# A change to a kernel

A Trainium2 kernel in raw Bass. Each change is traced through the code before it is run; then its result is given, and at the end why.

## The inputs

From the reference program:

~~~python
D_MODEL = 1024
BATCH = 1
SEQ = 512
DEPTH = 1
DEC_BATCH = 8
DEC_SEQ = 1
PAST_LEN = 4096
PAGE_SIZE = 128
N_META = 16
MIX_WIDTH = D_MODEL
SSM_WIDTH = MIX_WIDTH // 2
CONV_WIDTH = MIX_WIDTH - SSM_WIDTH
SSM_GROUP_CH = 16
SSM_GROUPS = SSM_WIDTH // SSM_GROUP_CH
SSM_STATE = 64
CONV_HEADS = 8
CONV_HEAD_DIM = CONV_WIDTH // CONV_HEADS
CONV_K = 3
N_EXPERTS = 32
TOP_K = 4
D_FF = D_MODEL
SWIGLU_LIMIT = 7.0
SWIGLU_ALPHA = 1.702
MOE_BLOCK = 128
EPS = 1e-5
DT_MIN = 1e-3
DT_MAX = 1e-1
kernel_name = "hymba_s5_shortconv_moe_step"
~~~

The reference program's inputs, by name, type and shape:

~~~text
x_prompt: float32 [1, 512, 1024]
x_sample: float32 [8, 1, 1024]
state_ssm_re: float32 [1, 8, 32, 64]
state_ssm_im: float32 [1, 8, 32, 64]
state_conv: float32 [1, 8, 2, 512]
meta_tokens: float32 [16, 1024]
norm_mix: float32 [1, 1024]
w_in: float32 [1, 1024, 2048]
ssm_a_re: float32 [1, 32, 64]
ssm_a_im: float32 [1, 32, 64]
ssm_log_dt: float32 [1, 32]
ssm_b_re: float32 [1, 32, 64, 16]
ssm_b_im: float32 [1, 32, 64, 16]
ssm_c_re: float32 [1, 32, 16, 64]
ssm_c_im: float32 [1, 32, 16, 64]
ssm_d: float32 [1, 512]
w_glu: float32 [1, 512, 512]
b_glu: float32 [1, 512]
conv_w: float32 [1, 3, 512]
norm_out_ssm: float32 [1, 512]
norm_out_conv: float32 [1, 512]
w_out: float32 [1, 1024, 1024]
norm_ffn: float32 [1, 1024]
w_router: float32 [1, 1024, 32]
b_router: float32 [1, 32]
w_gate_up: float32 [1, 32, 1024, 2048]
b_gate_up: float32 [1, 32, 2048]
w_down: float32 [1, 32, 1024, 1024]
b_down: float32 [1, 32, 1024]
norm_final: float32 [1024]
~~~

## The kernel

This version passes the check below. Parts that the changes do not touch are left out, as marked.

~~~python
import math
from contextlib import ExitStack
import concourse.bass as bass
from concourse import mybir
F32 = mybir.dt.float32
F32R = mybir.dt.float32r
BF16 = mybir.dt.bfloat16
I32 = mybir.dt.int32
U32 = mybir.dt.uint32
ALU = mybir.AluOpType
ACT = mybir.ActivationFunctionType
AX_X = mybir.AxisListType.X
P = 128
D = 1024
KD = D // P
NMETA, SEQ, NDEC = 16, 512, 8
NPROMPT = NMETA + SEQ
TOK = NPROMPT + NDEC
# ... lines 19 to 21 left out
MT = W // P
GROUPS, GCH, NS = 32, 16, 64
GP = GROUPS // 2
# ... lines 25 to 29 left out
E = 32
# ... lines 31 to 33 left out
LIMIT = 7.0
ALPHA = 1.702
# ... lines 36 to 52 stand in the diff
NOVER = TOK * TOPK // Q_SLOTS + 1
Q_TILES = TOK // Q_SLOTS + 1
# ... lines 55 to 57 left out
SLOTS = 6
MISS = 4096.0
# ... lines 60 to 71 left out
def hybrid_step(nc, a, out):
    scratch = {
        "u": nc.dram_tensor("u_shuffle", [W, CH, YC], F32).ap(),
        "hf": nc.dram_tensor("ffn_in", [TOK, D], F32).ap(),
        "acc": nc.dram_tensor("token_sums", [TOK, D], F32).ap(),
        "bias": nc.dram_tensor("bias_rows", [E, 4, 3, 512], BF16).ap(),
    }
    with ExitStack() as ctx:
        def sb(stack, name, shape, dt=F32):
            return stack.enter_context(nc.sbuf_tensor(name, shape, dt))
        def sem(name):
            return ctx.enter_context(nc.semaphore(name))
        bank = [ctx.enter_context(nc.psum_tensor(f"bank{i}", [P, 512], F32)) for i in range(8)]
        keep = {
            "x": sb(ctx, "x", [P, NT, D]),
            "ident": sb(ctx, "ident", [P, P]),
            "ones": sb(ctx, "ones_col", [P, 1]),
            "conv_ss": sb(ctx, "conv_ss", [P, NT]),
            "pcol": sb(ctx, "pcol", [P, PC]),
                "ring_lo": sb(ctx, "ring_lo", [P, 16, 1024]),
        }
        with ExitStack() as st:
# ... lines 94 to 100 left out
            with ExitStack() as s2:
# ... lines 102 to 104 left out
                landed = keep["landed"]
                experts(nc, a, out, scratch, s2, sb, sem, bank, keep, mid, tables, landed)
def mixer(nc, a, out, scratch, stack, sb, sem, bank, keep, mid):
    def buf(name, shape, dt=F32):
        return sb(stack, name, shape, dt)
    x, ident = keep["x"], keep["ident"]
# ... lines 111 to 145 left out
    FIRST = ((0, 2), (2, 3), (3, NT))
# ... lines 147 to 172 left out
    NM, CW, NOS, NOC, DS, BG = 0, 8, 20, 24, 28, 32
# ... lines 174 to 180 left out
    x_in = [sem(f"m_x_in{i}") for i in range(NT)]
# ... lines 182 to 632 left out
        def done(ins):
            count[0] += 1
            ins.then_inc(dve_step, 1)
            dve.wait_ge(dve_step, count[0])
# ... lines 637 to 695 left out
        mag, rho, kk, r, hh, h2, sn, vs, t0, t1, cs, er, ei, er2, ei2, nr, den, cr, ci = (sm[:, i, :] for i in range(19))
        are, aim, dre, dim = (par[:, i, :] for i in range(4))
        BIG = 12582912.0
# ... lines 699 to 779 left out
        def wide(v):
            return v.rearrange("p (g t h) -> p g t h", g=GP, t=CH)
# ... lines 782 to 908 left out
def loop_tables(stack, sb):
    return {
        "rank": sb(stack, "rank", [P, NT, E]),
        "slotval": sb(stack, "slotval", [P, NT, E, 2, 3], BF16),
        "iota_s": sb(stack, "iota_s", [P, P]),
        "iota_h": sb(stack, "iota_h", [P, P]),
        "iota_q": sb(stack, "iota_q", [P, P]),
        "one_b": sb(stack, "one_b", [P, 1], BF16),
        "bias": sb(stack, "bias", [P, 512], BF16),
# ... lines 918 to 920 left out
        "spare": sb(stack, "spare", [P, 1]),
        "zero": sb(stack, "zero", [P, 1]),
        "full": sb(stack, "full", [P, 1]),
# ... lines 924 to 933 stand in the diff
        src = a["w_gate_up"][0].rearrange("e (p k) n -> e p k n", p=P)[e, :, 2 * j:2 * j + 2, :]
        dst = keep["ring_lo"][:, 4 * j:4 * j + 4, :].rearrange("p (k u) n -> p k (u n)", k=2)
# ... lines 936 to 940 left out
def bias_load(eng, scratch, tb, e, c):
    return eng.dma_start(tb["bias"][32 * c:32 * c + 3, :], scratch["bias"][e, c])
def bias_load_small(eng, scratch, rows_b, e, c):
    src = scratch["bias"].rearrange("e (f h) r (u n) -> e h u r f n", f=2, u=2)[e, c // 2, c % 2]
    return eng.dma_start(rows_b[32 * c:32 * c + 3, :].rearrange("r (f n) -> r f n", f=2), src)
# ... lines 946 to 949 left out
def router(nc, a, scratch, stack, sb, sem, bank, keep, mid, tb):
    def buf(name, shape, dt=F32):
        return sb(stack, name, shape, dt)
    x, ident = keep["x"], keep["ident"]
    ymix, cmix, w_out = mid["ymix"], mid["cmix"], mid["w_out"]
    xg, onehot = loop_views(mid)[0], loop_views(mid)[1]
    sq = buf("sq", [P, MT, TOK])
    gffn = buf("gffn", [P, D])
    hf = buf("hf", [P, 2, D])
# ... lines 959 to 962 left out
    tri = buf("tri", [P, P], BF16)
    mixv = buf("mixv", [P, 3, 2 * NT])
    row = buf("row", [P, 5, NT])
    lg = buf("lg", [P, NT, E])
    top = buf("top", [P, NT, 8])
# ... lines 968 to 973 stand in the diff
    gate = buf("gate", [P, NT, E])
# ... lines 975 to 982 left out
    tokv = buf("tokv", [P, NT])
# ... lines 984 to 989 stand in the diff
    pos_rank_i = buf("pos_rank_i", [P, NPOS], I32)
    pos_rank = buf("pos_rank", [P, NPOS])
    order_row = buf("order_row", [E, E])
# ... lines 993 to 997 left out
    by_size = buf("by_size", [E, 1])
    at_pos = buf("at_pos", [E, NPOS], BF16)
    cap = buf("cap", [E, 2])
    left_over = buf("left_over", [E, 1])
    tiles_in = buf("tiles_in", [E, Q_TILES])
    extra = buf("extra", [E, 1])
    extra_b = buf("extra_b", [E, 1], BF16)
    before = buf("before", [E, 1])
# ... lines 1006 to 1015 left out
    keep["landed"] = [sem(f"landed{j}") for j in range(LOADS)]
    keep["loop"] = {n: sem("e_" + n) for n in "onehot idx x_in xT_psum x_hi x_lo w_hi w_lo sel_psum bias_used".split()}
    e = keep["loop"]
    keep["rest"] = {"onehot": (s["consts"], 1), "sel_psum": (s["first_psum"], 1), "sel": (s["mix_var"], 1), "row": (s["mix_root"], 1),
                    "idx": (s["wr"], 1), "x_in": (sem("rest_x_in"), 0), "xT": (s["count_psum"], 1), "x_s": (s["xg_clear"], 1),
                    "sums": (s["upto_psum"], 1), "clip": (s["extra"], 1), "sig": (s["tabs"], 1), "h": (s["held"], 1),
                    "hT": (s["rank_psum"], NT), "h_s": (s["exp"], NT), "y_psum": (s["x_var"], NT), "y_sb": (s["x_root"], NT),
                    "stored": (sem("rest_stored"), 0), "used": (s["mask"], NT), "bias": (s["wr_in"], 32)}
# ... lines 1024 to 1027 left out
    bias_in, bias_in0 = keep["spent"]["bias_in"]
    acc_set, acc_set0 = keep["spent"]["acc_set"]
    bdn_in, bdn_in0 = keep["spent"]["bdn_in"]
    keep["bd_added"] = sem("bd_added")
# ... lines 1032 to 1042 stand in the diff
        if q == 0:
            o = 32 * (2 * h + c)
# ... lines 1045 to 1047 left out
    def _(sp):
        sp.dma_start(w_r[:], a["w_router"][0].rearrange("(k p) e -> p k e", p=P)).then_inc(s["wr_in"], 16)
        sp.dma_start(b_r[:], a["b_router"].to_broadcast([P, E])).then_inc(s["wr_in"], 16)
# ... lines 1051 to 1055 left out
        for q, i in enumerate(TILES):
            if q == Q:
                sp.wait_ge(s["mm"], 4 * Q + 3)
                for j in (4, 5):
                    weight_load(sp, a, keep, mid, 0, j).then_inc(keep["landed"][j], 16)
            sp.wait_ge(s["x_new"], 2 * q + 2)
            sp.dma_start(scratch["acc"][i * P:i * P + rows(i), :], x[0:rows(i), i, :]).then_inc(acc_set, 16)
            sp.wait_ge(s["hf"], q + 1)
# ... lines 1064 to 1070 stand in the diff
        sp.wait_ge(e["x_in"], 16)
        for j in range(6, LOADS):
            weight_load(sp, a, keep, mid, 0, j).then_inc(keep["landed"][j], 16)
    @block.gpsimd
    def _(pool):
        g = nc.gpsimd
        steps = [0]
        def done(ins):
            steps[0] += 1
# ... lines 1080 to 1094 stand in the diff
            pool.dma_start(bq[c * E:(c + 1) * E, :], a["b_gate_up"][0][:, c * 512:(c + 1) * 512]).then_inc(s["bias_in"], 16)
        done(g.memset(tb["one_b"][:], 1.0))
        pool.wait_ge(s["bias_in"], 64)
# ... lines 1098 to 1103 left out
        for c in range(4):
            pool.dma_start(scratch["bias"][:, c], bparts[c * E:(c + 1) * E]).then_inc(s["bias_set"], 16)
        pool.wait_ge(s["bias_set"], 16 * 4)
        pool.wait_ge(s["mm"], 4 * NT)
        g.memset(xg, 0.0).then_inc(s["xg_clear"], 1)
        pool.wait_ge(s["xg_clear"], 1)
# ... lines 1110 to 1117 stand in the diff
        def near_rsqrt(out, half, v, signal):
            count[0] += 1
# ... lines 1120 to 1122 left out
        def take_xT(q):
            n = rows(TILES[q])
            act.wait_ge(s["xT_psum"], q + 1)
# ... lines 1126 to 1182 left out
        act.wait_ge(s["hf"], NT)
# ... lines 1184 to 1189 left out
        act.wait_ge(s["gT_psum"], 2)
# ... lines 1191 to 1203 stand in the diff
            i, n = TILES[0], rows(TILES[0])
# ... lines 1205 to 1303 left out
        nc.tensor.transpose(bank[3][:, 0:P], gate4[:, Q].rearrange("p c e -> p (c e)"), ident[:]).then_inc(s["gT_psum"], 1)
# ... lines 1305 to 1313 left out
        for i in range(NT):
            last = nc.tensor.matmul(bank[6][:, 208:214], onehot[:, i, :], tb["slotval"][:, i, 0, :, :].rearrange("p b c -> p (b c)"),
# ... lines 1316 to 1329 stand in the diff
    def _(dve):
        v = nc.vector
        steps = [0]
        def done(ins):
            steps[0] += 1
            ins.then_inc(s["step"], 1)
            dve.wait_ge(s["step"], steps[0])
# ... lines 1337 to 1352 left out
        v.tensor_reduce(fold[:], ident[:].rearrange("p (c e) -> p e c", c=P // E), AX_X, ALU.add)
        dve.wait_ge(s["mix_root"], 1)
        done(newton(mixv[:, 0], mixv[:, 1], mixv[:, 2]))
# ... lines 1356 to 1386 stand in the diff
            dve.wait_ge(s["mm"], 4 * q + 2 * h + 1)
# ... lines 1388 to 1390 left out
        def variance(q):
            i, n = TILES[q], rows(TILES[q])
            dve.wait_ge(s["xsq"], 2 * q + 2)
            v.tensor_scalar(row[0:n, 2, i:i + 1], row[0:n, 0, i:i + 1], row[0:n, 1, i:i + 1], EPS, ALU.add, ALU.add).then_inc(s["x_var"], 1)
# ... lines 1395 to 1406 left out
        def pick_experts(q):
# ... lines 1408 to 1421 left out
                v.tensor_reduce(mask_b[:, i, :], eqk[:], AX_X, ALU.max).then_inc(s["mask"], 1)
# ... lines 1423 to 1429 stand in the diff
            dve.wait_ge(s["mask"], q + 1)
# ... lines 1431 to 1450 left out
        def positions():
# ... lines 1452 to 1454 left out
            done(v.scalar_tensor_tensor(out=key_col[:], in0=bank[6][0:E, 240:241], scalar=float(E), in1=order_col[:], op0=ALU.mult, op1=ALU.add))
            done(v.tensor_scalar(larger[:], key_row[:], key_col[:, 0:1], None, ALU.is_gt))
            done(v.tensor_reduce(by_size[:], larger[:], AX_X, ALU.add))
# ... lines 1458 to 1471 stand in the diff
            v.tensor_copy(tb["pos_i"][:], bank[7][:, 200:200 + NPOS])
            done(v.tensor_copy(before[:], bank[7][0:E, NT * E + 1:NT * E + 2]))
            v.tensor_scalar(begun[:], nth[0:E, 0:NB], before[:, 0:1], None, ALU.is_ge)
            v.tensor_tensor(first_b[:], cap[:, 0:1], before[:], ALU.subtract)
            done(v.tensor_tensor(upto[:], before[:], extra[:], ALU.add))
            v.scalar_tensor_tensor(out=held[:], in0=nth[0:E, 0:NB], scalar=upto[:, 0:1], in1=begun[:], op0=ALU.is_lt, op1=ALU.mult).then_inc(s["held"], 1)
            dve.wait_ge(e["sel_psum"], 1)
            v.tensor_copy(tb["over_i"][:, 0, :], bank[6][:, 256:256 + NB])
# ... lines 1480 to 1494 stand in the diff
        dve.wait_ge(s["wr_in"], 32)
        v.tensor_tensor(w_r[:], w_r[:], keep["pcol"][:, PC_NF:PC_NF + KD].unsqueeze(2).to_broadcast([P, KD, E]), ALU.mult).then_inc(s["wr"], 1)
# ... lines 1497 to 1522 left out
        dve.wait_ge(s["ranked"], NT)
# ... lines 1524 to 1530 stand in the diff
    def buf(name, shape, dt=F32):
# ... lines 1532 to 1543 stand in the diff
    xg, onehot = loop_views(mid)
    yo = yflat[:, D:2 * D]
    g_sb, u_sb, h_sb = (cflat[:, c * 512:(c + 1) * 512] for c in range(3))
    idx_next, zero = tb["idx_next"], tb["zero"]
    sel = buf("sel", [P, 2])
# ... lines 1549 to 1563 left out
    x_in = keep["x_in"]
    t = {n: v[0] for n, v in keep["spent"].items()}
    t0 = {n: v[1] for n, v in keep["spent"].items()}
# ... lines 1567 to 1578 left out
    def raw(j):
        if j < 16:
            k, half = SWEEP[j]
# ... lines 1582 to 1592 stand in the diff
        more = more_blocks(eng) if more is None else more
# ... lines 1594 to 1600 left out
    def expert_at(eng, q):
        return eng.value_load(tb["pos_i"][0:1, bass.ds(q, 1)], min_val=0, max_val=E - 1)
    @block.sync
    def _(sp):
# ... lines 1605 to 1612 left out
        def load_behind_wide(e, q, lq, small=False):
            (bias_rows_small if small else bias_rows)(e, q)
            for j in range(LOADS):
                sp.wait_ge(s["w_lo"], UNITS * lq + (4, 8, 14, 16, 18, 20, 22, 24)[j])
                weight_load(sp, a, keep, mid, e, j).then_inc(landed[j], 16)
        def load_behind_small(e, q, sq, small=False):
            (bias_rows_small if small else bias_rows)(e, q)
            for j in range(LOADS):
                sp.wait_ge(t["s_used"], t0["s_used"] + LOADS * sq + (j + 1))
                weight_load(sp, a, keep, mid, e, j).then_inc(landed[j], 16)
        def load_behind_rest(e, q, lq):
            bias_rows_small(e, q)
            for j in range(LOADS):
                sp.wait_ge(s["w_lo"], UNITS * lq + (4, 8, 14, 16, 18, 20, 22, 24)[j])
                if j % 4 < 3:
                    sp.wait_ge(r["used"], r0["used"] + 3 * (j // 4) + j % 4 + 1)
                else:
# ... lines 1630 to 1637 stand in the diff
            load_behind_wide(expert_at(sp, q + 2), q + 2, i + WIDES[run], not extra)
        with sp.Fori(0, PAIRS[0] - 1) as i:
# ... lines 1640 to 1676 left out
    def _(pool):
        pool.sem_inc(s["y_out"], 1)
        def gather(q, parts=1):
            pool.wait_ge(s["idx"], q + 1)
            pool.sem_inc(t["turns"], 1)
            nc.gpsimd.indirect_dma_start(xg[:, 0:D // parts], None, row_parts["hf", parts],
                                         bass.IndirectOffsetOnAxis(ap=idx_next[:, 0:1].bitcast(U32), axis=0),
                                         bounds_check=parts * TOK - 1, oob_is_err=False).then_inc(s["x_in"], 16)
        def scatter(q, side, parts=1):
            pool.wait_ge(s["y_sb"], q + 1)
            pool.sem_inc(t["turns"], 1)
            nc.gpsimd.indirect_dma_start(row_parts["acc", parts], bass.IndirectOffsetOnAxis(ap=row_cur[:, side:side + 1].bitcast(U32), axis=0),
                                         yo[:, 0:D // parts], None, bounds_check=parts * TOK - 1, oob_is_err=False,
                                         compute_op=ALU.add).then_inc(s["y_stored"], 16)
# ... lines 1691 to 1693 left out
        def gather_rest():
            pool.wait_ge(r["idx"], r0["idx"] + 1)
            pool.sem_inc(t["turns"], 1)
            nc.gpsimd.indirect_dma_start(x_rest, None, row_parts["hf", 4],
                                         bass.IndirectOffsetOnAxis(ap=rest_idx[:, 0:1].bitcast(U32), axis=0),
                                         bounds_check=4 * TOK - 1, oob_is_err=False).then_inc(r["x_in"], 16)
        def scatter_rest():
            pool.wait_ge(r["y_sb"], r0["y_sb"] + 1)
            pool.sem_inc(t["turns"], 1)
            nc.gpsimd.indirect_dma_start(row_parts["acc", 4], bass.IndirectOffsetOnAxis(ap=rest_idx[:, 0:1].bitcast(U32), axis=0),
                                         y_rest, None, bounds_check=4 * TOK - 1, oob_is_err=False,
# ... lines 1705 to 1710 left out
        def add_bias(q):
            i = TILES[q]
            pool.wait_ge(keep["bd_sb"], 2 * (q + 1))
            pool.dma_start(scratch["acc"][i * P:i * P + rows(i), :], keep["x"][0:rows(i), i, :], accum_op=ALU.add).then_inc(keep["bd_added"], 16)
        for q in range(3):
            add_bias(q)
        gather(1)
# ... lines 1718 to 1724 stand in the diff
        def pair(run, i, side, next_parts=2):
            q = RUNS[run] + 2 * i
            gather(q + 1)
            added(q - 1)
            scatter(q, side, 2)
# ... lines 1730 to 1736 stand in the diff
        added(FIRST_EXTRA - 1)
        scatter(FIRST_EXTRA, 0)
# ... lines 1739 to 1772 left out
    def _(act):
        def split(loads, lq, j, first=False):
            if j >= 16 and j % 2 == 0:
                act.wait_ge(landed[j // 2 - 4], 16 * loads)
            elif j < 16 and SWEEP[j][1] == 0 and SWEEP[j][0] % 2 == 0:
                act.wait_ge(landed[SWEEP[j][0] // 2], 16 * loads)
            if not first:
                act.wait_ge(s["w_used"], UNITS * lq + (j + 1 - SLOTS))
            nc.scalar.activation(high(j), raw(j), ACT.Copy).then_inc(s["w_hi"], 1)
# ... lines 1782 to 1807 left out
        def wide(q, side, lq, next_parts, loads):
            for j in range(SLOTS, UNITS):
                if j == 17:
                    gated(q, lq, 0)
                elif j == 20:
                    take_h(q, 0)
                elif j == 21:
                    gated(q, lq, 1)
                elif j == 23:
                    take_h(q, 1)
                split(loads, lq, j)
            if next_parts == 4:
                take_x_quarter(q + 1)
            elif next_parts == 2:
                take_x_small(q + 1)
            else:
                split(loads + 1, lq + 1, 0)
                take_x(q + 1)
                for j in range(1, SLOTS):
                    split(loads + 1, lq + 1, j)
            act.wait_ge(s["w_used"], UNITS * lq + UNITS)
            take_y(q, side, [4, 5], [512, 512])
# ... lines 1830 to 1838 left out
        def wide_with_rest(q, side, lq, loads):
# ... lines 1840 to 1856 left out
            take_y(q, side, [4, 5], [512, 512])
# ... lines 1858 to 1864 stand in the diff
                else:
                    act.wait_ge(t["s_used"], t0["s_used"] + LOADS * sq + 4)
                c = slice(256 * half, 256 * half + 256)
# ... lines 1868 to 1884 stand in the diff
            act.wait_ge(s["hT_psum"], 2 * q + 2)
            nc.scalar.activation(h_s[:, 0:2, :].rearrange("p j t -> p (j t)"), turned[:, 0:256], ACT.Copy).then_inc(s["h_hi"], 2)
        def quarter(q, sq, side=0):
            quarter_hidden(q, sq, bank[5])
            act.wait_ge(t["s_used"], t0["s_used"] + LOADS * sq + LOADS)
# ... lines 1890 to 1904 stand in the diff
        with act.Fori(0, PAIRS[1]) as i:
            pair(1, i, 1)
# ... lines 1907 to 1935 left out
    def _(pe):
# ... lines 1937 to 1976 left out
                last = nc.tensor.matmul(bank[b][:], tb["one_b"][32 * c:32 * c + 3, 0:1].to_broadcast([3, P]),
                                        tb["bias"][32 * c:32 * c + 3, :], start=True, stop=False)
# ... lines 1979 to 1983 left out
                last = nc.tensor.matmul(bank[0][32 * c:32 * c + 32, :], tb["one_b"][32 * c:32 * c + 3, 0:1].to_broadcast([3, 32]),
                                        tb["bias"][32 * c:32 * c + 3, :], start=True, stop=False)
# ... lines 1986 to 1990 left out
                nc.tensor.matmul(bank[7][32 * c:32 * c + 32, :], tb["one_b"][32 * c:32 * c + 3, 0:1].to_broadcast([3, 32]),
                                 bias_rest[32 * c:32 * c + 3, :], start=True, stop=False)
# ... lines 1993 to 1996 left out
                last = nc.tensor.matmul(bank[2 * half][64 * u:64 * u + 64, :], tb["one_b"][32 * c:32 * c + 3, 0:1].to_broadcast([3, 64]),
                                        tb["bias"][32 * c:32 * c + 3, :], start=True, stop=False)
            last.then_inc(s["bias_used"], 1)
        def wide(q, lq, e_next, next_parts):
            pe.wait_ge(s["x_lo"], lq + 1)
            for j in range(UNITS):
                if j == 6:
                    select(e_next, q + 1)
                if j == 14:
                    h_transposes(q, 0)
                if j == 16:
                    pe.wait_ge(s["h_lo"], 2 * lq + 1)
                    pe.wait_ge(s["y_free"], q + 1)
                if j == 18:
                    pe.wait_ge(s["idx"], q + 2)
                    h_transposes(q, 1)
                if j == 20:
                    pe.wait_ge(s["h_lo"], 2 * lq + 2)
                    x_transposes(q + 1, next_parts)
                    {1: set_bias, 2: set_bias_small, 4: set_bias_quarter}[next_parts](q + 1)
                products(lq, j)
# ... lines 2018 to 2111 left out
        def quarter(q, sq, loads, e_next, warm=False):
# ... lines 2113 to 2130 left out
        def small(q, sq, loads, e_next, with_rest=False):
            pe.wait_ge(t["x_s"], t0["x_s"] + sq + 1)
            for k, half in SWEEP:
                if half == 0 and k % 2 == 0:
                    pe.wait_ge(landed[k // 2], 16 * loads)
                if half == 1 and k == 7:
                    pe.wait_ge(s["y_free"], q + 1)
                    small_h_transposes(q, 0)
                small_gate_up(sq, half, k)
                if half == 0 and k == 1:
                    select(e_next, q + 1)
                if with_rest and half == 0 and k == 3:
                    select_rest(e_next)
            pe.wait_ge(s["h_hi"], 2 * q + 1)
            for k in range(KD):
                if k % 2 == 0:
                    pe.wait_ge(landed[4 + k // 2], 16 * loads)
                if k == 3:
                    small_h_transposes(q, 1)
                if k == 4:
                    pe.wait_ge(s["h_hi"], 2 * q + 2)
                    pe.wait_ge(s["idx"], q + 2)
                    x_transposes(q + 1, 1)
                    set_bias(q + 1)
                    if with_rest:
                        rest_x_transposes()
                small_down(k)
# ... lines 2158 to 2170 stand in the diff
        with pe.Fori(0, PAIRS[1]) as i:
            pair(1, i)
# ... lines 2173 to 2186 left out
    def _(dve):
# ... lines 2188 to 2195 left out
            v.tensor_reduce(sel[:], bank[b][:, 0:6].rearrange("p (a c) -> p a c", a=2), AX_X, ALU.add).then_inc(t["sel"], 1)
            dve.wait_ge(t["sel"], t0["sel"] + q + 1)
            if parts > 1:
                v.tensor_scalar(row_f[:], sel[:, 0:1], MISS, tb["spare"][:, 0:1], ALU.add, ALU.min).then_inc(t["row"], 1)
            else:
                v.tensor_scalar(idx_next[:], sel[:, 0:1], MISS, tb["spare"][:, 0:1], ALU.add, ALU.min).then_inc(s["idx"], 1)
        def part_row(sq, parts):
            dve.wait_ge(t["row"], t0["row"] + sq + 1)
            v.tensor_scalar(idx_next[:], row_f[:], float(parts), tb["upper" if parts == 2 else "quarter"][:, 0:1], ALU.mult, ALU.add).then_inc(s["idx"], 1)
# ... lines 2205 to 2208 left out
        def split(lq, j):
            dve.wait_ge(s["w_hi"], UNITS * lq + (j + 1))
            v.tensor_tensor(low(j), raw(j), high(j).bitcast(F32), ALU.subtract).then_inc(s["w_lo"], 1)
# ... lines 2212 to 2235 left out
        def next_slots(q, side, parts, sq, blocks_back=2, b=7):
            if blocks_back == 1:
                dve.wait_ge(s["y_out"], q + 1)
            elif blocks_back == 2:
                dve.wait_ge(s["y_out"], q)
            keep_slots(q, side)
            take_slots(q + 1, parts, b)
            if parts > 1:
                part_row(sq, parts)
        def wide(q, side, lq, e_next, next_parts, next_sq=None, blocks_back=2):
            pick(e_next, zero[:, 0:1], next_parts)
            for j in range(SLOTS, UNITS):
                if j == 11:
                    next_slots(q, side, next_parts, next_sq, blocks_back)
                elif j == 17:
                    swiglu(q, lq, 0)
                elif j == 20:
                    take_h(q, 0)
                elif j == 21:
                    swiglu(q, lq, 1)
                elif j == 23:
                    take_h(q, 1)
                split(lq, j)
            if next_parts == 1:
                split(lq + 1, 0)
                take_x(lq + 1)
                for j in range(1, SLOTS):
                    split(lq + 1, j)
        def rest_slots(e):
            v.scalar_tensor_tensor(out=onehot, in0=tb["rank"][:, :, bass.ds(e, 1)].to_broadcast([P, NT, P]), scalar=tb["full"][:, 0:1],
                                   in1=tb["iota_q"][:].unsqueeze(1).to_broadcast([P, NT, P]),
                                   op0=ALU.subtract, op1=ALU.is_equal).then_inc(r["onehot"], 1)
            dve.wait_ge(r["sel_psum"], r0["sel_psum"] + 1)
            v.tensor_reduce(rest_sel[:], bank[7][:, 8:14].rearrange("p (a c) -> p a c", a=2), AX_X, ALU.add).then_inc(r["sel"], 1)
            dve.wait_ge(r["sel"], r0["sel"] + 1)
# ... lines 2271 to 2279 stand in the diff
            small_swiglu(q, 1)
            split(lq, 0)
            split(lq, 1)
            take_x(lq)
            for j in range(2, SLOTS):
                split(lq, j)
# ... lines 2286 to 2314 left out
        def quarter(q, sq, e_next, base):
            pick(e_next, base, 4)
            quarter_swiglu(q)
            next_slots(q, 0, 4, sq + 1, blocks_back=1)
        def over(b):
# ... lines 2320 to 2334 stand in the diff
        with dve.Fori(0, PAIRS[1]) as i:
            pair(1, i, 1)
# ... lines 2337 to 2349 left out
        def done(ins):
            count[0] += 1
            ins.then_inc(t["step"], 1)
            dve.wait_ge(t["step"], t0["step"] + count[0])
# ... lines 2354 to 2389 left out
~~~

## The check

Each version is built for the chip and then run in the instruction-level simulator with its race detector on. The run must end, and the outputs must be finite and agree with the reference within bounds. A version can fail by a data race, a semaphore race, a deadlock, NaN or inf, wrong values, a read of memory that it has not written, or a refusal by the build. The simulator fills memory that was never written with NaN and refuses most reads of bytes that still belong to an earlier tile.

## Change 1, to the kernel above

~~~diff
--- before.py
+++ after.py
@@ -36,17 +36,17 @@
 GATE_MAX = LIMIT / (1.0 + math.exp(-ALPHA * LIMIT))
 S_SLOTS = P // 2
 Q_SLOTS = P // 4
-PAIRS = (3, 3, 3, 3)
-FIRST_EXTRA = 2 + 2 * PAIRS[0]
+PAIRS = (4, 3, 3, 3)
+FIRST_EXTRA = 2 * PAIRS[0]
 TOP = FIRST_EXTRA + 2 + 2 * PAIRS[1]
 SECOND_EXTRA = TOP + 1 + 2 * PAIRS[2]
 FINAL = SECOND_EXTRA + 2 + 2 * PAIRS[3]
 NPOS = FINAL + 1
-SMALL_RANK = sum(PAIRS) + 5
+SMALL_RANK = sum(PAIRS) + 4
 QUARTER_RANK = E - 2
-RUNS = (2, FIRST_EXTRA + 1, TOP + 1, SECOND_EXTRA + 1)
+RUNS = (0, FIRST_EXTRA + 1, TOP + 1, SECOND_EXTRA + 1)
 SMALLS = (0, PAIRS[0], PAIRS[0] + PAIRS[1] + 1, PAIRS[0] + PAIRS[1] + PAIRS[2] + 1)
-WIDES = (2, PAIRS[0] + 3, PAIRS[0] + PAIRS[1] + 4, PAIRS[0] + PAIRS[1] + PAIRS[2] + 5)
+WIDES = (0, PAIRS[0] + 1, PAIRS[0] + PAIRS[1] + 2, PAIRS[0] + PAIRS[1] + PAIRS[2] + 3)
 TOP_WIDE, BEFORE_TOP = WIDES[2] - 1, SMALLS[2] - 1
 LAST_SMALL = sum(PAIRS) + 2
 REST_AFTER = {0: 0, 1: 1, 4: 2, 5: 3, 8: 4, 9: 5, 10: 6, 11: 7}
@@ -924,10 +924,7 @@
         "upper": sb(stack, "upper", [P, 1]),
         "quarter": sb(stack, "quarter", [P, 1]),
         "idx_next": sb(stack, "idx_next", [P, 1], I32),
-        "x_hi": sb(stack, "x_hi", [P, KD, P], F32R),
-        "x_lo": sb(stack, "x_lo", [P, KD, P], F32R),
-        "w_hi0": sb(stack, "w_hi0", [P, 1, 1024], F32R),
-        "w_lo0": sb(stack, "w_lo0", [P, 1, 1024], F32R),
+        "x_s": sb(stack, "x_s", [P, MT, P]),
     }
 def weight_load(eng, a, keep, mid, e, j):
     if j < 4:
@@ -968,6 +965,7 @@
     topi = buf("topi", [P, NT, 8], U32)
     topf = buf("topf", [P, NT, 8])
     iota_i = buf("iota_i", [P, P], I32)
+    iota_c = buf("iota_c", [P, P])
     eqk = buf("eqk", [P, E, TOPK])
     mask_b = buf("mask_b", [P, NT, E], BF16)
     some = buf("some", [P, E])
@@ -984,6 +982,7 @@
     tok_i = buf("tok_i", [P, NT], I32)
     valid = buf("valid", [P, 1])
     sel0 = buf("sel0", [P, 1])
+    row0 = buf("row0", [P, 1])
     bq = buf("bq", [P, 512])
     bparts = buf("bparts", [P, 3, 512], BF16)
     count = buf("count", [E, 1])
@@ -1032,11 +1031,11 @@
     keep["tiles"] = TILES
     BD_BANK = [1, 2, 3, 4, 5, 0, 1, 2, 3, 5]
     BD_AFTER = {6: 1, 7: 2, 9: 5}
-    XT_BANK = (4, 7)
+    x_small = keep["spent"]["x_s"][0]
+    row_in, row_in0 = keep["spent"]["row"]
     RT = 1.0 / math.sqrt(D)
     NB = NOVER + 1
     BIG = 2.0 ** 20
-    unit0 = keep["ring_lo"][:, :, :].rearrange("p (k u) (f n) -> p k u f n", k=KD, f=2)[:, 0, :, 0, :]
     block = stack.enter_context(nc.Block())
     def w_out_psum(q, h, c):
         n = rows(TILES[q])
@@ -1064,7 +1063,7 @@
             sp.dma_start(scratch["hf"][i * P:i * P + rows(i), :], hf[0:rows(i), q % 2, :]).then_inc(hf_stored[q % 2], 16)
         sp.wait_ge(s["bias_set"], 16 * 4)
         for c in range(4):
-            bias_load(sp, scratch, tb, 0, c).then_inc(bias_in, 16)
+            bias_load_small(sp, scratch, tb["bias"], 0, c).then_inc(bias_in, 16)
         for c in range(2):
             sp.wait_ge(hf_stored[c], 16 * len(range(c, NT, 2)))
         sp.wait_ge(acc_set, acc_set0 + 16 * NT)
@@ -1080,15 +1079,15 @@
             ins.then_inc(s["pool_step"], 1)
             pool.wait_ge(s["pool_step"], steps[0])
         g.iota(iota_i[:], pattern=[[1, P]], base=0, channel_multiplier=0)
-        g.iota(pos_rank_i[:, 0:2], pattern=[[2, 2]], base=0, channel_multiplier=0)
         for run, n in enumerate(PAIRS):
             pairs = pos_rank_i[:, RUNS[run]:RUNS[run] + 2 * n].rearrange("p (i a) -> p a i", a=2)
-            g.iota(pairs[:, 0], pattern=[[1, n]], base=SMALL_RANK + SMALLS[run], channel_multiplier=0)
-            g.iota(pairs[:, 1], pattern=[[1, n]], base=WIDES[run] + 1 - run // 2, channel_multiplier=0)
-        g.iota(pos_rank_i[:, FIRST_EXTRA:FIRST_EXTRA + 1], pattern=[[0, 1]], base=WIDES[1], channel_multiplier=0)
-        g.iota(pos_rank_i[:, TOP - 1:TOP], pattern=[[0, 1]], base=SMALL_RANK + BEFORE_TOP, channel_multiplier=0)
+            g.iota(pairs[:, 0], pattern=[[1, n]], base=SMALL_RANK - 1 + SMALLS[run], channel_multiplier=0)
+            g.iota(pairs[:, 1], pattern=[[1, n]], base=WIDES[run] + 2 - run // 2, channel_multiplier=0)
+        g.iota(pos_rank_i[:, FIRST_EXTRA:FIRST_EXTRA + 1], pattern=[[0, 1]], base=WIDES[1] + 1, channel_multiplier=0)
+        g.iota(pos_rank_i[:, TOP - 1:TOP], pattern=[[0, 1]], base=SMALL_RANK - 1 + BEFORE_TOP, channel_multiplier=0)
         g.iota(pos_rank_i[:, TOP:TOP + 1], pattern=[[0, 1]], base=1, channel_multiplier=0)
-        g.iota(pos_rank_i[:, SECOND_EXTRA:SECOND_EXTRA + 1], pattern=[[0, 1]], base=WIDES[3] - 1, channel_multiplier=0)
+        g.iota(pos_rank_i[:, SECOND_EXTRA:SECOND_EXTRA + 1], pattern=[[0, 1]], base=WIDES[3], channel_multiplier=0)
+        g.iota(pos_rank_i[:, 0:1], pattern=[[0, 1]], base=0, channel_multiplier=0)
         g.iota(pos_rank_i[:, FINAL - 1:NPOS], pattern=[[1, 2]], base=E - 2, channel_multiplier=0)
         g.iota(tok_i[:], pattern=[[P, NT]], base=0, channel_multiplier=1).then_inc(s["tabs"], 1)
         for c in range(4):
@@ -1110,8 +1109,9 @@
         for c in range(2):
             pool.wait_ge(hf_stored[c], 16 * len(range(c, NT, 2)))
         pool.wait_ge(e["idx"], 1)
-        g.indirect_dma_start(xg, None, scratch["hf"], bass.IndirectOffsetOnAxis(ap=tb["idx_next"][:, 0:1].bitcast(U32), axis=0),
-                             bounds_check=TOK - 1, oob_is_err=False).then_inc(e["x_in"], 16)
+        g.indirect_dma_start(xg[:, 0:D // 2], None, scratch["hf"].rearrange("t (c d) -> (t c) d", c=2),
+                             bass.IndirectOffsetOnAxis(ap=tb["idx_next"][:, 0:1].bitcast(U32), axis=0),
+                             bounds_check=2 * TOK - 1, oob_is_err=False).then_inc(e["x_in"], 16)
     @block.scalar
     def _(act):
         count = [0]
@@ -1191,13 +1191,10 @@
         nc.scalar.activation(gT[:, Q * P:NT * P], bank[3][:, 0:P], ACT.Copy).then_inc(s["gT"], 1)
         for j in range(5, 2 * Q):
             take_bias(j)
-        act.wait_ge(keep["landed"][0], 16)
-        nc.scalar.activation(tb["w_hi0"][:, 0, :].rearrange("p (u n) -> p u n", u=2), unit0, ACT.Copy).then_inc(e["w_hi"], 1)
         for j in range(2 * Q, 2 * NT):
             take_bias(j)
-        for h in range(2):
-            act.wait_ge(*((s["gT_psum"], 3), (e["xT_psum"], 1))[h])
-            nc.scalar.activation(tb["x_hi"][:, 4 * h:4 * h + 4, :].rearrange("p k t -> p (k t)"), bank[XT_BANK[h]][:], ACT.Copy).then_inc(e["x_hi"], 1)
+        act.wait_ge(e["xT_psum"], 1)
+        nc.scalar.activation(tb["x_s"][:, :, :].rearrange("p j t -> p (j t)"), bank[4][:], ACT.Copy).then_inc(x_small, 1)
     @block.tensor
     def _(pe):
         def project_small():
@@ -1316,14 +1313,14 @@
                                     start=(i == 0), stop=(i == NT - 1))
         last.then_inc(e["sel_psum"], 1)
         pe.wait_ge(e["x_in"], 16)
-        for h in range(2):
-            for k in range(4 * h, 4 * h + 4):
-                last = nc.tensor.transpose(bank[XT_BANK[h]][:, (k % 4) * P:(k % 4 + 1) * P], xg[:, k * P:(k + 1) * P], ident[:])
-            last.then_inc(s["gT_psum"] if h == 0 else e["xT_psum"], 1)
+        for k in range(4):
+            last = nc.tensor.transpose(bank[4][:, k * P:(k + 1) * P], xg[:, k * P:(k + 1) * P], ident[:])
+        last.then_inc(e["xT_psum"], 1)
         pe.wait_ge(keep["bd_sb"], 9)
         pe.wait_ge(bias_in, bias_in0 + 64)
-        for c, b in enumerate((0, 2, 1, 3)):
-            last = nc.tensor.matmul(bank[b][:], tb["one_b"][32 * c:32 * c + 3, 0:1].to_broadcast([3, P]),
+        for c in (0, 2, 1, 3):
+            half, u = c // 2, c % 2
+            last = nc.tensor.matmul(bank[2 * half][64 * u:64 * u + 64, :], tb["one_b"][32 * c:32 * c + 3, 0:1].to_broadcast([3, 64]),
                                     tb["bias"][32 * c:32 * c + 3, :], start=True, stop=False)
         last.then_inc(e["bias_used"], 1)
     @block.vector
@@ -1356,31 +1353,34 @@
         slotval = tb["slotval"]
         def tables():
             dve.wait_ge(s["tabs"], 1)
-            v.tensor_copy(tb["iota_s"][:], iota_i[:])
-            v.tensor_copy(tb["iota_h"][:].rearrange("p (h c) -> p h c", h=2), iota_i[:, 0:S_SLOTS].unsqueeze(1).to_broadcast([P, 2, S_SLOTS]))
+            v.tensor_copy(iota_c[:], iota_i[:])
+            v.tensor_copy(tb["iota_s"][:].rearrange("p (e f b) -> p e f b", e=16, f=2), iota_i[:].rearrange("p (b f e) -> p e f b", e=16, f=2))
+            v.tensor_copy(tb["iota_h"][:].rearrange("p (h a b) -> p h a b", h=2, b=4),
+                          iota_i[:, 0:S_SLOTS].rearrange("p (b a) -> p a b", b=4).unsqueeze(1).to_broadcast([P, 2, S_SLOTS // 4, 4]))
             done(v.tensor_copy(tokv[:], tok_i[:]))
             v.tensor_scalar(valid[:], tokv[:, NT - 1:NT], float(TOK), None, ALU.is_lt)
-            v.tensor_scalar(tri[:], tb["iota_s"][:], tokv[:, 0:1], None, ALU.is_gt)
+            v.tensor_scalar(tri[:], iota_c[:], tokv[:, 0:1], None, ALU.is_gt)
             done(v.memset(slotval[:], 0.0))
             for i in range(NT):
                 v.memset(slotval[:, i, :, 0, 0], i * P - MISS)
             v.memset(tb["zero"][:], 0.0)
             v.memset(tb["full"][:], float(P))
-            v.tensor_copy(tb["iota_q"][:].rearrange("p (c s) -> p c s", c=4), iota_i[:, 0:Q_SLOTS].unsqueeze(1).to_broadcast([P, 4, Q_SLOTS]))
+            v.tensor_copy(tb["iota_q"][:].rearrange("p (c a b) -> p c a b", c=4, b=4),
+                          iota_i[:, 0:Q_SLOTS].rearrange("p (b a) -> p a b", b=4).unsqueeze(1).to_broadcast([P, 4, Q_SLOTS // 4, 4]))
             v.tensor_scalar(tb["upper"][:], tokv[:, 0:1], S_SLOTS - 0.5, None, ALU.is_gt)
             v.tensor_scalar(tb["quarter"][:], tokv[:, 0:1], Q_SLOTS - 0.5, None, ALU.is_gt)
             v.tensor_copy(expert_b[:], tokv[0:E, 0:1])
             v.tensor_scalar(order_col[:], tokv[0:E, 0:1], 0.5, BIG, ALU.is_lt, ALU.mult)
-            v.tensor_scalar(order_row[:], tb["iota_s"][0:E, 0:E], 0.5, BIG, ALU.is_lt, ALU.mult)
+            v.tensor_scalar(order_row[:], iota_c[0:E, 0:E], 0.5, BIG, ALU.is_lt, ALU.mult)
             done(v.tensor_copy(pos_rank[:], pos_rank_i[:]))
             for c in (2, 3):
                 done(v.scalar_tensor_tensor(out=tb["quarter"][:], in0=tokv[:, 0:1], scalar=c * Q_SLOTS - 0.5, in1=tb["quarter"][:], op0=ALU.is_gt, op1=ALU.add))
             v.tensor_tensor(order_col[:], order_col[:], tokv[0:E, 0:1], ALU.subtract)
-            v.tensor_tensor(order_row[:], order_row[:], tb["iota_s"][0:E, 0:E], ALU.subtract)
+            v.tensor_tensor(order_row[:], order_row[:], iota_c[0:E, 0:E], ALU.subtract)
             v.tensor_scalar(tb["spare"][:], tokv[:, 0:1], float(TOK), None, ALU.add)
             done(v.tensor_copy(slotval[:, :, :, 0, 1], tokv[:, 0:1].unsqueeze(2).to_broadcast([P, NT, E])))
         rank = tb["rank"]
-        iota_e = tb["iota_s"][:, 0:E]
+        iota_e = iota_c[:, 0:E]
         def residual(q, h):
             i, n = TILES[q], rows(TILES[q])
             xv = x[0:n, i, h * 512:(h + 1) * 512]
@@ -1423,7 +1423,7 @@
             v.tensor_tensor(gate[:, i, :], lg[:, i, :], top[:, i, 0:1].to_broadcast([P, E]), ALU.subtract).then_inc(s["sub"], 1)
         def slot_rows(lo, hi):
             return v.scalar_tensor_tensor(out=onehot[:, lo:hi, :], in0=rank[:, lo:hi, 0:1].to_broadcast([P, hi - lo, P]), scalar=tb["zero"][:, 0:1],
-                                          in1=tb["iota_s"][:].unsqueeze(1).to_broadcast([P, hi - lo, P]), op0=ALU.subtract, op1=ALU.is_equal)
+                                          in1=tb["iota_h"][:].unsqueeze(1).to_broadcast([P, hi - lo, P]), op0=ALU.subtract, op1=ALU.is_equal)
         def take_ranks(q):
             i = TILES[q]
             dve.wait_ge(s["rank_psum"], q + 1)
@@ -1458,14 +1458,15 @@
             v.tensor_scalar(at_pos[:], pos_rank[0:E, :], by_size[:, 0:1], None, ALU.is_equal)
             v.tensor_scalar(cap[:, 0:1], by_size[:], SMALL_RANK - 0.5, float((P - S_SLOTS) // Q_SLOTS), ALU.is_lt, ALU.mult)
             done(v.tensor_scalar(cap[:, 1:2], by_size[:], 1.0, 1.0, ALU.is_equal, ALU.add))
+            v.scalar_tensor_tensor(out=cap[:, 0:1], in0=by_size[:], scalar=0.5, in1=cap[:, 0:1], op0=ALU.is_gt, op1=ALU.mult)
             done(v.scalar_tensor_tensor(out=cap[:, 1:2], in0=by_size[:], scalar=QUARTER_RANK - 0.5, in1=cap[:, 1:2], op0=ALU.is_lt, op1=ALU.add))
             done(v.tensor_tensor(cap[:, 0:1], cap[:, 0:1], cap[:, 1:2], ALU.add))
             done(v.scalar_tensor_tensor(out=left_over[:], in0=cap[:, 0:1], scalar=-float(Q_SLOTS), in1=count[:], op0=ALU.mult, op1=ALU.add))
-            done(v.tensor_scalar(tiles_in[:], tb["iota_s"][0:E, 0:Q_TILES], float(Q_SLOTS), left_over[:, 0:1], ALU.mult, ALU.is_lt))
+            done(v.tensor_scalar(tiles_in[:], iota_c[0:E, 0:Q_TILES], float(Q_SLOTS), left_over[:, 0:1], ALU.mult, ALU.is_lt))
             done(v.tensor_reduce(extra[:], tiles_in[:], AX_X, ALU.add))
             v.tensor_copy(extra_b[:], extra[:]).then_inc(s["extra"], 1)
         def overflow_tables():
-            nth = tb["iota_s"]
+            nth = iota_c
             positions()
             gate_parts(Q)
             dve.wait_ge(s["upto_psum"], 1)
@@ -1480,15 +1481,6 @@
             v.tensor_scalar(tb["over_i"][:, 1, :], bank[6][:, 256 + NB:256 + 2 * NB], 0.5, None, ALU.is_gt)
             done(v.tensor_tensor(over_f[:], bank[6][:, 256 + 2 * NB:256 + 3 * NB], nth[:, 0:NB], ALU.add))
             v.tensor_scalar(tb["over_base"][:], over_f[:], float(Q_SLOTS), None, ALU.mult)
-            dve.wait_ge(e["w_hi"], 1)
-            v.tensor_tensor(tb["w_lo0"][:, 0, :].rearrange("p (u n) -> p u n", u=2), unit0,
-                            tb["w_hi0"][:, 0, :].rearrange("p (u n) -> p u n", u=2).bitcast(F32), ALU.subtract).then_inc(e["w_lo"], 1)
-            for h in range(2):
-                dve.wait_ge(e["x_hi"], h + 1)
-                c = slice(4 * h, 4 * h + 4)
-                last = v.tensor_tensor(tb["x_lo"][:, c, :].rearrange("p k t -> p (k t)"), bank[XT_BANK[h]][:],
-                                       tb["x_hi"][:, c, :].rearrange("p k t -> p (k t)").bitcast(F32), ALU.subtract)
-            last.then_inc(e["x_lo"], 1)
         dve.wait_ge(keep["x_again"], 16 * NT)
         residual(0, 0)
         residual(0, 1)
@@ -1524,7 +1516,9 @@
         slot_rows(TILES[Q], TILES[Q] + 1).then_inc(e["onehot"], 1)
         dve.wait_ge(s["first_psum"], 1)
         done(v.tensor_reduce(sel0[:], bank[6][:, 200:203], AX_X, ALU.add))
-        v.tensor_scalar(tb["idx_next"][:], sel0[:], MISS, tb["spare"][:, 0:1], ALU.add, ALU.min).then_inc(e["idx"], 1)
+        v.tensor_scalar(row0[:], sel0[:], MISS, tb["spare"][:, 0:1], ALU.add, ALU.min).then_inc(row_in, 1)
+        dve.wait_ge(row_in, row_in0 + 1)
+        v.tensor_scalar(tb["idx_next"][:], row0[:], 2.0, tb["upper"][:, 0:1], ALU.mult, ALU.add).then_inc(e["idx"], 1)
         gates(Q)
         overflow_tables()
 def experts(nc, a, out, scratch, stack, sb, sem, bank, keep, mid, tb, landed):
@@ -1532,12 +1526,13 @@
         return sb(stack, name, shape, dt)
     ident = keep["ident"]
     ring_lo, ring_hi = keep["ring_lo"], mid["w_out"]
-    w_hi = buf("w_hi", [P, SLOTS - 1, 1024], F32R)
-    w_lo = buf("w_lo", [P, SLOTS - 1, 1024], F32R)
-    x_hi, x_lo = tb["x_hi"], tb["x_lo"]
+    w_hi = buf("w_hi", [P, SLOTS, 1024], F32R)
+    w_lo = buf("w_lo", [P, SLOTS, 1024], F32R)
+    x_hi = buf("x_hi", [P, KD, P], F32R)
+    x_lo = buf("x_lo", [P, KD, P], F32R)
     h_hi = buf("h_hi", [P, KD, P], F32R)
     h_lo = buf("h_lo", [P, KD, P], F32R)
-    x_s = buf("x_s", [P, MT, P])
+    x_s = tb["x_s"]
     h_s = buf("h_s", [P, MT, P])
     yflat = mid["ymix"][:, :, :].rearrange("p m t -> p (m t)")
     cflat = mid["cmix"][:, :, :].rearrange("p m t -> p (m t)")
@@ -1582,11 +1577,9 @@
             return gu[:, k, :, half, :]
         return ring_hi[:, j - 16, :].rearrange("p (u n) -> p u n", u=2)
     def high(j):
-        slot = j % SLOTS
-        return (tb["w_hi0"][:, 0, :] if slot == 0 else w_hi[:, slot - 1, :]).rearrange("p (u n) -> p u n", u=2)
+        return w_hi[:, j % SLOTS, :].rearrange("p (u n) -> p u n", u=2)
     def low(j):
-        slot = j % SLOTS
-        return (tb["w_lo0"][:, 0, :] if slot == 0 else w_lo[:, slot - 1, :]).rearrange("p (u n) -> p u n", u=2)
+        return w_lo[:, j % SLOTS, :].rearrange("p (u n) -> p u n", u=2)
     def more_blocks(eng):
         return eng.value_load(tb["over_i"][0:1, 1, 0:1], min_val=0, max_val=1)
     def overflow(eng, work, more=None):
@@ -1630,8 +1623,6 @@
                     done = ("sums", "y_psum")[j // 4]
                     sp.wait_ge(r[done], r0[done] + 1)
                 weight_load(sp, a, keep, mid, e, j).then_inc(landed[j], 16)
-        load_behind_wide(expert_at(sp, 1), 1, 0)
-        load_behind_wide(expert_at(sp, 2), 2, 1, True)
         def pair_loads(run, i, extra=False):
             q = RUNS[run] + 2 * i
             load_behind_small(expert_at(sp, q + 1), q + 1, i + SMALLS[run])
@@ -1718,7 +1709,7 @@
         for q in range(3, NT):
             add_bias(q)
         pool.wait_ge(keep["bd_added"], 16 * NT)
-        scatter(0, 0)
+        scatter(0, 0, 2)
         gather(2, 2)
         added(0)
         scatter(1, 1)
@@ -1730,7 +1721,7 @@
             gather(q + 2, next_parts)
             added(q)
             scatter(q + 1, 1 - side)
-        with pool.Fori(0, PAIRS[0] - 1) as i:
+        with pool.Fori(1, PAIRS[0] - 1) as i:
             pair(0, i, 0)
         pair(0, PAIRS[0] - 1, 0, 1)
         gather(FIRST_EXTRA + 1, 2)
@@ -1858,7 +1849,7 @@
         def take_x_rest():
             act.wait_ge(r["xT"], r0["xT"] + 1)
             nc.scalar.activation(xs_rest[:, :, :].rearrange("p j t -> p (j t)"), bank[5][:, 0:256], ACT.Copy).then_inc(r["x_s"], 1)
-        def small(q, side, sq, loads, lq, with_rest=False):
+        def small(q, side, sq, loads, lq, with_rest=False, first=False):
             for half in range(2):
                 if half == 0:
                     act.wait_ge(t["s_first"], t0["s_first"] + sq + 1)
@@ -1868,17 +1859,17 @@
                 nc.scalar.activation(g_sb[:, c], bank[2 * half][:, 0:256], ACT.Gelu_apprx_sigmoid).then_inc(s["sig"], 1)
                 act.wait_ge(s["hT_psum"], 2 * q + half + 1)
                 nc.scalar.activation(h_s[:, 2 * half:2 * half + 2, :].rearrange("p j t -> p (j t)"), bank[5][:, c], ACT.Copy).then_inc(s["h_hi"], 1)
-            split(loads + 1, lq, 0)
-            split(loads + 1, lq, 1)
+            split(loads + 1, lq, 0, first)
+            split(loads + 1, lq, 1, first)
             take_x(q + 1)
-            split(loads + 1, lq, 2)
-            split(loads + 1, lq, 3)
+            split(loads + 1, lq, 2, first)
+            split(loads + 1, lq, 3, first)
             if with_rest:
                 take_x_rest()
             act.wait_ge(t["s_used"], t0["s_used"] + LOADS * sq + LOADS)
             take_y(q, side, [4], [512])
-            split(loads + 1, lq, 4)
-            split(loads + 1, lq, 5)
+            split(loads + 1, lq, 4, first)
+            split(loads + 1, lq, 5, first)
         def quarter_hidden(q, sq, turned):
             act.wait_ge(t["s_used"], t0["s_used"] + LOADS * sq + 4)
             nc.scalar.activation(g_sb[:, 0:256], bank[0][:, 0:256], ACT.Gelu_apprx_sigmoid).then_inc(s["sig"], 2)
@@ -1890,15 +1881,13 @@
             take_y(q, side, [4], [256])
             take_x_quarter(q + 1)
         act.sem_inc(s["y_free"], 1)
-        for j in range(1, SLOTS):
-            split(1, 0, j, first=True)
-        wide(0, 0, 0, 1, 1)
-        wide(1, 1, 1, 2, 2)
         def pair(run, i, side, next_parts=2):
             q = RUNS[run] + 2 * i
             small(q, side, i + SMALLS[run], q + 1, i + WIDES[run])
             wide(q + 1, 1 - side, i + WIDES[run], next_parts, q + 2)
-        with act.Fori(0, PAIRS[0] - 1) as i:
+        small(0, 0, 0, 1, 0, first=True)
+        wide(1, 1, 0, 2, 2)
+        with act.Fori(1, PAIRS[0] - 1) as i:
             pair(0, i, 0)
         pair(0, PAIRS[0] - 1, 0, 1)
         wide(FIRST_EXTRA, 0, WIDES[1] - 1, 2, FIRST_EXTRA + 1)
@@ -2158,13 +2147,12 @@
         def over(b):
             set_bias_quarter(b + NPOS)
             quarter(b + NPOS, b + (LAST_SMALL + 1), b + (NPOS + 1), over_expert(pe, b + 1))
-        wide(0, 0, expert_at(pe, 1), 1)
-        wide(1, 1, expert_at(pe, 2), 2)
         def pair(run, i, next_parts=2):
             q = RUNS[run] + 2 * i
             small(q, i + SMALLS[run], q + 1, expert_at(pe, q + 1))
             wide(q + 1, i + WIDES[run], expert_at(pe, q + 2), next_parts)
-        with pe.Fori(0, PAIRS[0] - 1) as i:
+        pair(0, 0)
+        with pe.Fori(1, PAIRS[0] - 1) as i:
             pair(0, i)
         pair(0, PAIRS[0] - 1, 1)
         wide(FIRST_EXTRA, WIDES[1] - 1, expert_at(pe, FIRST_EXTRA + 1), 2)
@@ -2271,9 +2259,9 @@
             v.tensor_scalar(rest_row[:], rest_sel[:, 0:1], MISS, tb["spare"][:, 0:1], ALU.add, ALU.min).then_inc(r["row"], 1)
             dve.wait_ge(r["row"], r0["row"] + 1)
             v.tensor_scalar(rest_idx[:], rest_row[:], 4.0, tb["quarter"][:, 0:1], ALU.mult, ALU.add).then_inc(r["idx"], 1)
-        def small(q, side, lq, e_next, with_rest=False):
+        def small(q, side, lq, e_next, with_rest=False, blocks_back=2):
             pick(e_next, zero[:, 0:1], 1)
-            next_slots(q, side, 1, None)
+            next_slots(q, side, 1, None, blocks_back)
             if with_rest:
                 rest_slots(e_next)
             small_swiglu(q, 0)
@@ -2320,15 +2308,13 @@
             quarter(b + NPOS, b + (LAST_SMALL + 1), over_expert(dve, b + 1), tb["over_base"][:, bass.ds(b + 1, 1)])
         dve.wait_ge(s["sel_psum"], 1)
         v.tensor_reduce(sel[:], bank[6][:, 208:214].rearrange("p (a c) -> p a c", a=2), AX_X, ALU.add).then_inc(t["sel"], 1)
-        for j in range(1, SLOTS):
-            split(0, j)
-        wide(0, 0, 0, expert_at(dve, 1), 1, blocks_back=0)
-        wide(1, 1, 1, expert_at(dve, 2), 2, 0)
         def pair(run, i, side, next_parts=2):
             q = RUNS[run] + 2 * i
             small(q, side, i + WIDES[run], expert_at(dve, q + 1))
             wide(q + 1, 1 - side, i + WIDES[run], expert_at(dve, q + 2), next_parts, i + (SMALLS[run] + 1))
-        with dve.Fori(0, PAIRS[0] - 1) as i:
+        small(0, 0, 0, expert_at(dve, 1), blocks_back=0)
+        wide(1, 1, 0, expert_at(dve, 2), 2, SMALLS[0] + 1)
+        with dve.Fori(1, PAIRS[0] - 1) as i:
             pair(0, i, 0)
         pair(0, PAIRS[0] - 1, 0, 1)
         wide(FIRST_EXTRA, 0, WIDES[1] - 1, expert_at(dve, FIRST_EXTRA + 1), 2, SMALLS[1])
~~~

### Trace

1. The diff, in order.
- Constants: PAIRS (4,3,3,3); FIRST_EXTRA, SMALL_RANK, RUNS and WIDES are re-based, so position 0 becomes a small block.
- `loop_tables`: drops x_hi, x_lo, w_hi0 and w_lo0; adds x_s.
- Router buffers: adds iota_c and row0. XT_BANK and unit0 go; x_small and row_in are taken from `spent`.
- SP: the first bias uses the small layout.
- Pool: iota ranks are re-based, with column 0 rewritten; the first gather takes half rows.
- ACT: the w_hi and x_hi splits are replaced by one copy, bank 4 to x_s.
- PE: four transposes into bank 4; biases go to banks 0 and 2 in 64-partition halves.
- DVE: iota_s, iota_h and iota_q are permuted; iota_c is the plain ordinal; cap, row0 and idx change; the splits are removed.
- Experts: x_hi, x_lo and six-slot w_hi/w_lo become local. On all engines the two leading wides go, replaced by small(0), wide(1) and loops from 1 on ACT, PE, DVE and Pool.

2. Do positions and ranks still cover 32 experts? FIRST_EXTRA=8, TOP=8+2+6=16, SECOND_EXTRA=16+1+6=23, FINAL=23+2+6=31, NPOS=32. SMALL_RANK=17. SMALLS=(0,4,8,11), WIDES=(0,5,9,13).
- Wide ranks: run 0 has 2..5, FIRST_EXTRA 6, run 1 7..9, TOP 1, run 2 10..12, SECOND_EXTRA 13, run 3 14..16.
- Small ranks: run 0 writes 16..19, and column 0 then becomes 0. Run 1 has 20..22, TOP-1 has 16+7=23, run 2 24..26, run 3 27..29, and the last two 30 and 31.
- Rank 16 is used once (wide, run 3), so this is a permutation.

3. Column 0 of `pos_rank_i` is written twice: by `g.iota(pairs[:, 0], ...)` in run 0, and later by `g.iota(pos_rank_i[:, 0:1], ...)`. No semaphore wait stands between them. Is that an unordered write pair? Both are Pool instructions over the same partitions. The Trainium skill's GPSIMD page says that core k serves its own 16 partitions and starts instruction N+1 when it finishes its share of N, and it warns only of partitions written by a different core. Each byte therefore comes from one core in order, and several iotas lie between. The DVE reader waits for `s["tabs"]`, attached to the last iota. A detector demanding a semaphore for same-engine rewrites would object; `done(v.memset(slotval[:], 0.0))` before the column memsets shows caution of that kind on DVE. This stays a residual risk.

4. Capacity of rank 0. The first cap column is 2 for ranks below 16.5. The new line multiplies it by `by_size > 0.5`, giving 0. The second column is 1+1=2. The total is 2 tiles, or 64 slots, matching a small block. The new instruction reads cap[:,0:1] after a `done` that follows its writer, and the next `done` precedes the reader. Rank 1 gets 2+2+1=5 and the other wides 4. Tokens left over go to the overflow tables.

5. Permuted iotas. iota_s at e*8+f*4+b holds b*32+f*16+e: a bijection on 0..127. iota_h repeats a bijection on 0..63 twice (2*16*4=128). iota_q repeats 0..31 four times (4*8*4=128). Operands have a partition dimension and three free dimensions. Each is used with is_equal to make a one-hot, so order within a block is free, since idx and gate come from the same one-hot. Ordinal uses (tri, order_row, iota_e, tiles_in, nth) now read iota_c, written before `done(tokv)`.

6. First index. slot_rows uses iota_h, so partitions p and p+64 find the same token. row0 increments row_in, DVE waits row_in0+1, then idx = 2*row0 + upper. An empty slot has row ≥ 536, so idx ≥ 1072 > 1071 and is skipped; xg was cleared by the memset, and its completion is waited. Later `part_row(sq=1)` waits t0+2, so the count for sq=0 is exactly this one.

7. Does x_s reach PE? Pool gathers 512 columns, PE waits for e["x_in"] 16, four transposes fill bank 4 (4*128=512 fp32, one bank), the last increments e["xT_psum"], and ACT waits 1 and writes all 512 elements of `tb["x_s"]`. That increments x_small, the `spent` x_s that small waits for at t0+0+1. Experts bind `x_s = tb["x_s"]`, the same bytes. The removed third gT_psum increment loses its only printed waiter.

8. Bias. `bias_load_small` makes four DMAs of 16, so bias_in0+64 holds. Banks 0 and 2 get partitions 64u..64u+63, in the same form as the loop's small bias. The wait `bd_sb` ≥ 9 leaves only BD_BANK[9]=5 outstanding, and neither 0 nor 2 is bank 5. Bank 5 is used earlier than before, by small's h transposes; they are preceded by `pe.wait_ge(s["y_free"], q + 1)`, and ACT raises y_free in the experts block.

9. First block counts. ACT small(0,0,0,1,0,first): splits 0..5 wait landed ≥ 32 for the second weight load, skip w_used, and raise w_hi to 6. DVE split(0,j) waits w_hi j+1. Before, the router gave unit 0; now both come from small. take_x(1) on ACT and take_x(0) on DVE supply x_hi and x_lo, and PE wide(1, lq 0) waits x_lo 1. xT_psum still gets one increment from block 0. The body of take_x is left out.

10. Loads. Loop `sp.Fori(0, 3)` keeps i=0: load_behind_small(expert 1, sq 0) waits s_used steps 1..8, which small(0) makes; load_behind_wide(expert 2, lq 0, small bias) follows. PE loads for q=0 and 2 are 1 and 3, and ACT's for q=1 is 2, matching landed 16, 32, 48. Middle trip i=2: q=4, sq 2, lq 2 on all engines. Last, pair(0,3): q=6, lq 3, then FIRST_EXTRA with lq 4 = WIDES[1]-1.

11. Pool and DVE order. gather(1) full, scatter(0,0,2) half rows, gather(2,2), added(0), scatter(1,1), then i=1: gather(3). This matches pair(0,0) with the missing added(-1). DVE small(0) uses blocks_back=0, so no y_out wait, as nothing has been scattered; wide(1) waits y_out ≥ 1, met by the Pool's initial increment, as the former second block did. part_row there has sq=1.

12. Space. Router life loses 16 KiB per partition and gains 2 KiB for x_s plus about 0.5 KiB. The experts' own sum is unchanged. Slots 0..5 index six-deep buffers.

13. Forecast. Counts, ranks and buffers agree in every printed line. The riskiest new access is the double write of `pos_rank_i[:, 0]`; it closes by the order of one Q7 core on its own partitions and by the `s["tabs"]` wait. A pass is the likelier result, with a data race next.

Verdict before the run: it passes the check (chance of passing: 70 in 100).

### Result

The version failed with a data race.

~~~text
RaceCondition: Single-core race (core 0)
WRITE(pos_rank_i) without proper synchronization with prior op WRITE(pos_rank_i) which is Pool instruction #64, but this WRITE is only synchronized with Pool instructions through #61.
Prior Instruction I-1657 :  PL Iota out=[dt.int32@pos_rank_i_set:[[32, 128], [2, 4]]] pattern=[[1, 4]] base=16 channel_multiplier=0 
Current Instruction I-1669 :  PL Iota out=[dt.int32@pos_rank_i_set:[[32, 128], [1, 1]]] pattern=[[0, 1]] base=0 channel_multiplier=0 
~~~

## Trying a fix

Step 3 named this pair and wrongly closed it by core order. Pool #64, `pairs[:, 0]` of run 0 with base 16, writes columns 0, 2, 4 and 6. The added `pos_rank_i[:, 0:1]` rewrites column 0, ordered only through #61. Run 0 should leave that column out, as every other column is written once.

~~~diff
--- before.py
+++ after.py
@@ -1082,5 +1082,6 @@
         for run, n in enumerate(PAIRS):
             pairs = pos_rank_i[:, RUNS[run]:RUNS[run] + 2 * n].rearrange("p (i a) -> p a i", a=2)
-            g.iota(pairs[:, 0], pattern=[[1, n]], base=SMALL_RANK - 1 + SMALLS[run], channel_multiplier=0)
+            skip = 1 if run == 0 else 0
+            g.iota(pairs[:, 0, skip:n], pattern=[[1, n - skip]], base=SMALL_RANK - 1 + SMALLS[run] + skip, channel_multiplier=0)
             g.iota(pairs[:, 1], pattern=[[1, n]], base=WIDES[run] + 2 - run // 2, channel_multiplier=0)
         g.iota(pos_rank_i[:, FIRST_EXTRA:FIRST_EXTRA + 1], pattern=[[0, 1]], base=WIDES[1] + 1, channel_multiplier=0)
~~~

Run 0 now writes 17, 18 and 19 to columns 2, 4 and 6, and column 0 gets only its 0, so no column has two writers and all 32 ranks stay distinct. No semaphore count or buffer changes. The interleaved writes of `pairs[:, 1]` raised no race, so disjoint strides should be accepted. The remaining risk is a fault this early stop hid, in the new first small block or in the bank reuse. A pass is likelier. Chance of passing: 72 in 100.

The patched version failed with a data race.

~~~text
RaceCondition: Single-core race (core 0)
READ(sel) without proper synchronization with prior op WRITE(sel) which is DVE instruction #527, but this READ is only synchronized with DVE instructions through #526.
Prior Instruction I-11027 : DVE TensorReduce wait:S[e_sel_psum]>=1 out=[dt.float32@sel_set:[[2, 128], [1, 2]]] in=[dt.float32@bank6_set+208:[[512, 128], [3, 2], [1, 3]]] op=AluOpType.add axis=AxisListType.X  update:S[r_gates]++1
Current Instruction I-11043 : DVE TensorCopy out=[dt.float32@gate_cur_set:[[2, 128], [1, 1]]] in=[dt.float32@sel_set+1:[[2, 128], [1, 1]]]  update:S[e_curd]++1
~~~

### A second try, on top of the first

The first fault is gone: the `pos_rank_i` pair no longer shows, and a fault it hid does. DVE #527 is the `v.tensor_reduce(sel[:], bank[6][:, 208:214]...)` that opens the experts' DVE stream; it raises `t["sel"]`, named `r_gates` in the message. The reader copies `sel` column 1 into `gate_cur` and is ordered only through #526. It is likely in the left-out body of `keep_slots`. The kernel ran splits 1 to 10, with waits on `w_hi`, before `next_slots`. The added `small(0, 0, 0, ..., blocks_back=0)` calls `next_slots` straight after `pick`, with no printed wait covering the reduce. Later blocks wait in `take_slots`, for `t0["sel"] + q + 1`. The opening reduce stands for q = 0, so it needs `t0["sel"] + 1` right after it. The `rest_sel` reduce already has its wait.

~~~diff
--- before.py
+++ after.py
@@ -2310,4 +2310,5 @@
         dve.wait_ge(s["sel_psum"], 1)
         v.tensor_reduce(sel[:], bank[6][:, 208:214].rearrange("p (a c) -> p a c", a=2), AX_X, ALU.add).then_inc(t["sel"], 1)
+        dve.wait_ge(t["sel"], t0["sel"] + 1)
         def pair(run, i, side, next_parts=2):
             q = RUNS[run] + 2 * i
~~~

The wait is met by the reduce before it, the first increment over `t0["sel"]`, and the next, in `take_slots(1)`, waits for two. It adds no increment, so no later count moves, and it cannot deadlock, since the reduce depends only on `sel_psum`. It covers every read of `sel` in the first block. What stays open is another ordering that the old splits gave by accident, or a wrong value in the permuted slots. A pass is likelier. Chance of passing: 74 in 100.

The patched version passed the check.

The pass confirms both ends: run 2 no longer showed the `pos_rank_i` pair, and the last run shows no race on `sel`. The first patch takes run 0's iota off column 0; the added wait orders the read behind the reduce. Nothing ran on a chip. Placing the reader in `keep_slots` rested on left-out lines. The first try says that step 3 "wrongly closed" the pair; step 3 left "a residual risk", and step 13 closed it.

## Why change 1 failed

The first message supplies the deciding rule: for this check two Pool writes to the same bytes need a wait that covers the first one's completion, or an explicit drain between them, even on one queue. Before the change `RUNS[0]` was 2, and the separate iota over `pos_rank_i[:, 0:2]` was disjoint from every run.

The second fault follows the same rule for a read after a write on DVE: the reader needs a wait that covers the reduce. What likely protected `sel` before was the chain through `split`: its waits on `w_hi` gave order by way of other engines before block 0 reached `next_slots`.

On a chip, likely only the checker objects to the iotas. Both start at partition 0 over 128 partitions, so the same core serves each byte, and the Trainium skill's GPSIMD page has a core start N+1 after finishing its share of N; not run. For `sel`, the skill's VectorE page measures stale reads between consecutive DVE instructions with no semaphore, and none once one DVE instruction stands between, as `pick` likely does here.

The trace in hindsight. Step 3 saw the pair and wrote that "A detector demanding a semaphore for same-engine rewrites would object", yet left it as "a residual risk", and step 13 closed it "by the order of one Q7 core on its own partitions and by the `s["tabs"]` wait". That wait orders the DVE reader, not the two writers. The check runs a race detector, and the Pool block's own `done` waits on `s["pool_step"]`; neither iota uses it.

Step 11 looked at `blocks_back=0` only for `y_out`. It did not ask what ordered the opening reduce into `sel` once the splits before `next_slots` were gone. The second run showed that no wait did, and the patched version passes with `dve.wait_ge(t["sel"], t0["sel"] + 1)` behind that reduce.

To carry over. When re-based ranges make a later Pool write overlap an earlier one, look for a completion wait, direct or by way of other engines, or an explicit drain between the two writers themselves, or remove the overlap; a wait in front of the reader, or queue order, does not satisfy this race detector. When a change removes work between a write and its read on one engine, ask whether that work's waits were what ordered them.
